# A change to a kernel

A Trainium2 kernel in raw Bass. Each change is traced through the code before it is run; then its result is given, and at the end why.

## The inputs

From the reference program:

~~~python
D_MODEL = 1024
BATCH = 1
SEQ = 256
DEPTH = 4
N_MIXERS = 3
GRID_W = 64
D_FF = 2816
NORM_EPS = 1e-6
HG_HEADS = 8
HG_DK = D_MODEL // HG_HEADS
HG_DV = D_MODEL // HG_HEADS
HG_CHUNK = 16
NA_HEADS = 16
NA_HEAD_DIM = D_MODEL // NA_HEADS
NA_WIN_R = 8
NA_WIN_C = 16
MLA_HEADS = 16
MLA_Q_LORA = 768
MLA_KV_LORA = 256
MLA_NOPE = 64
MLA_ROPE = 32
MLA_V = 64
ROPE_THETA = 10000.0
Q_BLOCK = 128
N_A = (DEPTH + 2) // 3
N_B = (DEPTH + 1) // 3
N_C = DEPTH // 3
NEG_INF = -1e30
DEPTH_2 = 2
HEAD_DIM = 64
CONV_CH = 256
CONV_K = 31
SC_CH = 256
SC_K = 3
SWA_Q_HEADS = 4
SWA_KV_HEADS = 2
WINDOW = 128
BLOCK = 128
FOX_HEADS = 4
N_BUCKETS = 32
MAX_DISTANCE = 128
N_BRANCH = 4
EPS = 1e-6
NEG_INF_2 = -1e30
SWA_COLS = (SWA_Q_HEADS + 2 * SWA_KV_HEADS) * HEAD_DIM
FOX_COLS = 3 * FOX_HEADS * HEAD_DIM + FOX_HEADS
SPLITS = tuple(int(s) for s in np.cumsum(_SIZES)[:-1])
IN_COLS = int(sum(_SIZES))
_drawn_inputs = setup_inputs
def setup_inputs(seed=0):
    out = dict(first_inputs(seed))
    for name, value in second_inputs(seed + 1).items():
        if name != "x":
            out[name + "_2"] = value
    return out
def setup_inputs(seed=0):
    import zlib
    import numpy as np
    out = dict(_drawn_inputs(seed))
    spreads = {}
    factors = {'na_q_norm': 8.0,
     'na_k_norm': 8.0,
     'mla_q_a_norm': 8.0,
     'mla_kv_a_norm': 8.0,
     'mla_q_norm': 8.0,
     'mla_k_norm': 8.0,
     'conf_dw_b_2': 4.549,
     'conf_ln_g_2': 45.752,
     'conf_ln_b_2': 113.125,
     'swa_q_norm_2': 50.442,
     'swa_k_norm_2': 56.626,
     'swa_sink_2': 200.0,
     'fox_q_norm_2': 54.164,
     'fox_k_norm_2': 58.955,
     'ffn2_norm_2': 12.257,
     'rel_bias_2': 49.096,
     'ffn1_norm_2': 8.0,
     'b_forget_2': 28.056,
     'mix_norm_2': 2.68}
    for name, (base, spread) in spreads.items():
        noise = np.random.default_rng([zlib.crc32(name.encode()), seed]).standard_normal(out[name].shape)
        drawn = base * np.exp(spread * noise) if base else spread * noise
        out[name] = __import__('jax').numpy.asarray(drawn.astype(out[name].dtype))
    for name, factor in factors.items():
        out[name] = (out[name] * factor).astype(out[name].dtype)
    return out
~~~

## The kernel

This version passes the check below. Parts that the changes do not touch are left out, as marked.

~~~python
from contextlib import ExitStack
import numpy as np
import concourse.bass as bass
from concourse import mybir
F32 = mybir.dt.float32
F32R = mybir.dt.float32r
BF16 = mybir.dt.bfloat16
U8 = mybir.dt.uint8
ACT = mybir.ActivationFunctionType
ALU = mybir.AluOpType
AX_X = mybir.AxisListType.X
P = 128
T = 256
TT = T // P
D = 1024
KC = D // P
# ... lines 17 to 21 left out
LOW = 3
# ... lines 23 to 38 left out
GRID_W = 64
NA_WIN_C = 16
# ... lines 41 to 46 left out
SWA_HEADS = 4
FOX_HEADS = 4
CONV_K = 31
# ... lines 50 to 68 left out
def _params():
    at = 0
    for name, width in (
# ... lines 72 to 74 left out
        + [(f"{n}{l}", w) for l in range(LAYERS_2) for n, w in (
            ("dw", 2 * CONV_K), ("dwb", 2), ("lng", 2), ("lnb", 2), ("sc", 2 * SC_K), ("swq", 1), ("swk", 1),
# ... lines 77 to 84 left out
def _consts():
    at = 0
    for name, width in (
        [("ident", P), ("ones", P), ("blk64", P), ("heads", 38), ("whole", 38), ("spread", 4 * P), ("r2n", 2 * P), ("n2r", 2 * P), ("blk32", P), ("rot", P)]
# ... lines 89 to 98 left out
    def up(self, sem, n=1):
        self[sem] = self.get(sem, 0) + n
        return self[sem]
    def now(self, sem):
        return self.get(sem, 0)
def build(nc, W, PRM, CST, START, RPB, XIN, OUT, TOE_ROWS, TOE):
    ctx = ExitStack()
    with ctx:
        def sb(name, shape, dt=F32):
            return ctx.enter_context(nc.sbuf_tensor(name, shape, dt))
        def sem(name):
            return ctx.enter_context(nc.semaphore(name))
        raw = sb("raw", [P, RAW, SLAB])
        high = sb("high", [P, HIGH, SLAB], F32R)
        low = sb("low", [P, LOW, SLAB], F32R)
# ... lines 114 to 120 left out
        sg = sb("sg", [P, 2, T])
        ends = sb("ends", [P, 2 * KC, T], F32R)
        oh, ol = ends[:, 0:KC, :], ends[:, KC:2 * KC, :]
        hidh = oh.rearrange("p (u a) t -> p u a t", u=4)[:, 0:2]
        hidl = oh.rearrange("p (u a) t -> p u a t", u=4)[:, 2:4]
# ... lines 126 to 144 left out
        low_ready = sem("low_ready")
# ... lines 146 to 164 left out
        vec_step = sem("vec_step")
# ... lines 166 to 171 left out
        evac = sem("evac")
        mid_done = sem("mid_done")
        sig_ready = sem("sig_ready")
# ... lines 175 to 184 left out
        tree_ready = sem("tree_ready")
        keys_ready = sem("keys_ready")
        tree_done = sem("tree_done")
        tree_taken = sem("tree_taken")
        forget_ready = sem("forget_ready")
        copied = sem("copied")
# ... lines 191 to 196 stand in the diff
        logits_ready = sem("logits_ready")
        exp_done = sem("exp_done")
        share_ready = sem("share_ready")
        p_ready = sem("p_ready")
        t_done = sem("t_done")
        pt_ready = sem("pt_ready")
# ... lines 203 to 216 left out
        ones = con("ones")
        def region(at, n=1):
            return work[:, at * KC * T:(at + n) * KC * T]
        def act3(at):
            return region(at).rearrange("p (c t) -> p c t", c=KC)
# ... lines 222 to 231 left out
        def tile_of(s, j, n=1):
            return high[:, s % HIGH, j * P:(j + n) * P], low[:, s % LOW, j * P:(j + n) * P]
# ... lines 234 to 239 left out
        hg_q, hg_qy, hg_qf = act3(0), act3(1), act3(2)
        hg_kg, hg_kx = act3(3), act3(4)
        hg_f = (act3(5), act3(6))
        hg_ad, hg_ao = act3(7), act3(8)
        hg_ks = act3(8)
        hg_v = region(9).rearrange("p (a n) -> p a n", a=TT)
        hg_sg = [hg_f[b // 2][:, 2 * (b % 2):2 * (b % 2) + 2, :] for b in range(4)]
        hg_km = act3(0)
        hg_o, hg_sq = act3(0), act3(3)
# ... lines 249 to 254 left out
        na_q, na_k = act3(0), act3(1)
        na_v = region(2).rearrange("p (a n) -> p a n", a=TT)
        na_b = region(4, 4).rearrange("p (h a r k) -> p h a r k", h=NA_HEADS, a=TT, r=4)
        ml_cq, ml_ckv, ml_sq = act3(0)[:, 0:6, :], act3(0)[:, 6:8, :], act3(1)
        ml_qn, ml_kn = act3(2), act3(5)
        ml_qr, ml_kr = act3(3)[:, 0:4, :], act3(3)[:, 4:8, :]
        ml_krr, ml_sqr, ml_krot = act3(4)[:, 0, :], act3(4)[:, 1:5, :], act3(4)[:, 5, :]
        ml_v = region(6).rearrange("p (a n) -> p a n", a=TT)
        ml_sqn = act3(7)
        br_q, br_k = act3(0)[:, 0:4, :], act3(0)[:, 4:8, :]
        br_v = region(1)[:, 0:TT * 3 * P].rearrange("p (a n) -> p a n", a=TT)
        br_conv = region(1)[:, 768:1280].rearrange("p (a t) -> p a t", a=2)
        br_sq = region(1)[:, 1280:1792].rearrange("p (a t) -> p a t", a=2)
        UPAD, SPAD = CONV_K - 1, SC_K - 1
# ... lines 269 to 273 left out
        br_m = act3(7)
# ... lines 275 to 279 left out
        x_squares = act3(2)
# ... lines 281 to 283 left out
        def _(sp):
            half = SLAB // 2
            def load(s):
                sp.wait_ge(low_ready, s - RAW + 1)
                sp.dma_start(raw[:, s % RAW, :], W[s]).then_inc(slab_loaded[s % RAW], 16)
            def load_rounds(first, end):
                with sp.Fori(first, end) as i:
                    for r in range(RAW):
                        sp.wait_ge(low_ready, i * RAW + (r - RAW + 1))
# ... lines 293 to 328 left out
        def _(pe):
# ... lines 330 to 332 left out
            def slab_in(s):
                pe.wait_ge(low_ready, s + 1)
# ... lines 335 to 357 left out
            def chunks(out, s, rhs, n_chunks=2, k_chunks=KC, first=0, wait=None):
# ... lines 359 to 370 left out
            def stats(lhs_rhs, n=T):
                b = stat_bank()
                out = b[:, :, :].rearrange("p a t -> p (a t)")[:, 0:n]
                for i, (lhs, rhs) in enumerate(lhs_rhs):
                    last = nc.tensor.matmul(out, lhs, rhs, start=(i == 0), stop=(i == len(lhs_rhs) - 1))
                last.then_inc(stat_done, 1)
# ... lines 377 to 388 left out
            def project(s, rhs=operand, **kw):
                slab_in(s)
                chunks(bank(), s, rhs, **kw).then_inc(slab_done, 1)
# ... lines 392 to 445 left out
            def ffn(s0, low_early):
                def gate(out, s):
                    return chunks(out, s, operand)
# ... lines 449 to 463 left out
                with pe.Fori(0, (FI - 1) // 2) as i:
                    for u in range(2):
                        s = s0 + 2 + 3 * u
                        pe.wait_ge(low_ready, i * TURN + (s + 1))
                        pe.wait_ge(evac, i * 4 + (base + 2 * u + 1))
                        gate(prod[0], s).then_inc(slab_done, 1)
                        pe.wait_ge(low_ready, i * TURN + (s + 2))
                        pe.wait_ge(evac, i * 4 + (base + 2 * u + 2))
                        gate(prod[1], s + 1).then_inc(slab_done, 1)
                        pe.wait_ge(low_ready, i * TURN + (s + 3))
# ... lines 474 to 482 left out
            def attention(kind, heads, scores, values):
# ... lines 484 to 488 left out
                for i in range(pairs + 3):
# ... lines 490 to 501 left out
                    if i >= 3:
                        pair = i - 3
                        if pair >= 2:
                            pe.wait_ge(ot_ready, ot_base + pair - 1)
# ... lines 506 to 519 left out
            def hg(s):
# ... lines 521 to 629 left out
                project(s + 20, mixed, wait=mix_ready)
# ... lines 631 to 682 left out
            def mla(s):
# ... lines 684 to 691 left out
                for j in range(2):
                    slab_in(s + 5 + j)
                    for u in range(2):
                        chunks(bank(), s + 5 + j, lambda k: operand(6 + k), k_chunks=2, first=8 * u).then_inc(mid_done, 1)
# ... lines 696 to 702 left out
                def rotate(sources):
                    pe.wait_ge(mix_ready, c.up(mix_ready))
# ... lines 705 to 722 left out
                for j in range(4):
                    project(s + 7 + j, k_chunks=6)
# ... lines 725 to 727 left out
                for j in range(2):
                    project(s + 11 + j, k_chunks=6)
                pe.wait_ge(sq_ready, c.up(sq_ready, 2))
                for r in range(4):
                    lengths(r, ml_sqr[:, r, :])
                    if r == 0:
                        for pair in range(2):
                            rotate([ml_qr[:, 2 * pair + i, :] for i in range(2)])
# ... lines 736 to 742 left out
            def branches(s):
# ... lines 744 to 746 left out
                for j in range(2, 4):
                    project(s + j)
                    head_sums("branches", j - 1, b)
                project(s + 4, n_chunks=1)
# ... lines 751 to 787 left out
                def branch(s, br):
                    slab_in(s)
                    for j in range(4):
                        last = chunks(bank(), s, lambda k: mixed(2 * br + k), k_chunks=2, first=4 * j)
                        if j < 3:
                            last.then_inc(mid_done, 1)
                    last.then_inc(slab_done, 1)
                project(s + 7)
                project(s + 8)
                scores(0, 2)
                project(s + 9)
                project(s + 10)
                scores(1, 4)
                turn(0)
                project(s + 11)
                project(s + 12)
# ... lines 804 to 806 left out
                project(s + 13)
                project(s + 14)
# ... lines 809 to 811 left out
                project(s + 15)
                pe.wait_ge(mix_ready, c.up(mix_ready))
                branch(s + 16, 2)
                outputs(2)
                turn(3)
                project(s + 17)
                project(s + 18)
# ... lines 819 to 836 stand in the diff
                for j in range(1, 4):
                    project(s + 32 + j, mixed)
            def br_scores(h, tt):
                tok = slice(tt * P, (tt + 1) * P)
                if h < SWA_HEADS:
# ... lines 842 to 859 left out
        def _(act):
# ... lines 861 to 863 left out
            def tables(name):
                if table[0] != name:
                    table[0] = name
                    act.preload_act_table_set(name)
            def root(width, rows=P):
                tables("natural_log_exp_and_others")
# ... lines 870 to 875 left out
            def split(s, i=None, turn=0):
                at = s if i is None else i * TURN + s
                loads = 16 * (s // RAW + 1)
                act.wait_ge(slab_loaded[s % RAW], loads if i is None else i * (16 * TURN // RAW) + loads)
                if s >= HIGH:
                    act.wait_ge(slab_done, at + (1 - HIGH))
                nc.scalar.activation(high[:, s % HIGH, :], raw[:, s % RAW, :], ACT.Copy).then_inc(high_ready, 1)
            def ahead(s, n=1):
                for j in range(s + HIGH, s + n + HIGH):
                    if j < SLABS + SPARE:
                        split(j)
# ... lines 887 to 893 left out
            def complete(gain, signal, s=None):
                for j in range(4):
# ... lines 896 to 898 left out
                    pair = slice(2 * j, 2 * j + 2)
                    last = nc.scalar.activation(x_squares[:, pair, :], x[:, pair, :], ACT.Square)
# ... lines 901 to 903 left out
            def sigmoid(out, src):
                tables("sigmoid_and_others")
                act.wait_ge(evac, c.up(evac))
                nc.scalar.activation(out, src, ACT.Sigmoid).then_inc(sig_ready, 1)
                c.up(sig_ready)
# ... lines 909 to 915 left out
            def ffn(s0, gain, toe_too=False):
                root(T)
                sigmoid(sg[:, :, :], gs[:, :, :])
# ... lines 919 to 922 left out
                with act.Fori(0, (FI - 1) // 2) as i:
                    for u in range(2):
                        act.wait_ge(evac, i * 4 + (base + 2 * u + 2))
                        nc.scalar.activation(sg[:, :, :], gs[:, :, :], ACT.Sigmoid).then_inc(sig_ready, 1)
                        for n in range(3):
                            split(s0 + 2 + 3 * u + n + HIGH, i)
                c.up(evac, 2 * FI - 1)
                c.up(sig_ready, FI - 1)
# ... lines 931 to 933 left out
            def attention(heads, kind):
                probs, probsT = buffers[kind]
                tables("natural_log_exp_and_others")
                pairs = heads // 2
                for i in range(pairs + 3):
# ... lines 939 to 950 left out
                    if i >= 3:
                        act.wait_ge(pv_done, c.up(pv_done))
                        nc.scalar.activation(oh[:, i - 3, :], stat[(i - 3) % 2][:, 0, :], ACT.Copy).then_inc(ot_high, 1)
            def hg(s, which, gain):
                b_grown, b_done = c.now(tree_ready), c.now(tree_done)
                def forget(d, b):
                    act.wait_ge(forget_ready, c.now(forget_ready))
                    sigmoid(sg[:, :, :], gs[:, :, :])
                    act.wait_ge(sig_ready, c.now(sig_ready))
# ... lines 960 to 1015 left out
                for n in range(3, 7):
                    keys(n, 1)
                    ahead(s + 13 + n)
                    sigmoid(sg[:, :, :], gs[:, :, :])
                tables("natural_log_exp_and_others")
# ... lines 1021 to 1084 left out
            def branches(s, gain, l):
# ... lines 1086 to 1097 left out
                act.wait_ge(aux_ready, c.up(aux_ready))
                nc.scalar.activation(br_l, br_cum, ACT.Exp, scale=-1.0).then_inc(act_step, 1)
                act.wait_ge(act_step, c.up(act_step))
                nc.scalar.activation(br_l, br_l, ACT.Ln, bias=con("ones", 0, 1, FOX_HEADS)).then_inc(log_ready, 1)
                c.up(evac, 1)
                skip_stat()
# ... lines 1104 to 1109 stand in the diff
                    tables("natural_log_exp_and_others")
                    for h in (2 * i, 2 * i + 1):
                        act.wait_ge(logits_ready, c.up(logits_ready))
                        st = small[:, h % 4, :]
                        for tt in range(TT):
                            last = nc.scalar.activation(probs[h % 4][:, tt, :], acc[2 * (i % 2) + h % 2][:, tt, :], ACT.Exp, bias=st[:, tt:tt + 1],
# ... lines 1116 to 1119 left out
                def scaled_shares(i):
                    for h in (2 * i, 2 * i + 1):
                        act.wait_ge(share_ready, c.up(share_ready))
                        st = small[:, h % 4, :]
                        for tt in range(TT):
                            last = nc.scalar.activation(probs[h % 4][:, tt, :], probs[h % 4][:, tt, :], ACT.Identity, scale=st[:, 6 + tt:7 + tt])
                        last.then_inc(p_ready, 1)
                def turned(i):
                    for u in range(2):
                        act.wait_ge(t_done, c.up(t_done))
                        nc.scalar.activation(probsT[u], acc[2 * (i % 2) + u][:, :, :], ACT.Copy).then_inc(pt_ready, 1)
                def output_high(i):
                    act.wait_ge(pv_done, c.up(pv_done))
                    nc.scalar.activation(oh[:, i, :], stat[i % 2][:, 0, :], ACT.Copy).then_inc(ot_high, 1)
                def gate(g):
# ... lines 1135 to 1163 stand in the diff
                output_high(2)
                gate(4)
                ahead(s + 17)
                gate(5)
                ahead(s + 18)
                output_high(3)
# ... lines 1170 to 1190 stand in the diff
                for j in range(4):
                    pair = slice(2 * j, 2 * j + 2)
                    act.wait_ge(merged, c.up(merged))
                    nc.scalar.activation(oh[:, pair, :], br_m[:, pair, :], ACT.Copy).then_inc(ot_high, 1)
                    if j == 2:
                        ahead(s + 31)
                complete(gain, evac, s + 32)
            tables("natural_log_exp_and_others")
# ... lines 1199 to 1210 left out
            for r in range(1, HIGH):
                split(r)
# ... lines 1213 to 1228 left out
        def _(dve):
# ... lines 1230 to 1233 left out
            def link(ins):
                ins.then_inc(vec_step, 1)
                dve.wait_ge(vec_step, c.up(vec_step))
            def own(ins, signal):
                ins.then_inc(signal, 1)
                dve.wait_ge(signal, c.up(signal))
# ... lines 1240 to 1247 left out
            def low_of(s, i=None):
                dve.wait_ge(high_ready, s + 1 if i is None else i * TURN + (s + 1))
                v.tensor_tensor(low[:, s % LOW, :], raw[:, s % RAW, :], high[:, s % HIGH, :].bitcast(F32),
                                ALU.subtract).then_inc(low_ready, 1)
            def lows(s, n=1):
                for j in range(s + LOW, s + n + LOW):
                    if j < SLABS + SPARE:
                        dve.wait_ge(slab_done, j + 1 - LOW)
                        low_of(j)
            def half_low(s, part, signal):
                if s >= LOW:
                    dve.wait_ge(slab_done, s + 1 - LOW)
                cols = slice(part * SLAB // 2, (part + 1) * SLAB // 2)
                v.tensor_tensor(low[:, s % LOW, cols], raw[:, s % RAW, cols], high[:, s % HIGH, cols].bitcast(F32),
                                ALU.subtract).then_inc(signal, 1)
            def variance(width, n, factor=1.0, rows=P):
# ... lines 1264 to 1266 left out
                v.tensor_scalar(var[0:rows, q, 0:width], stat[q][0:rows, :, :].rearrange("p a t -> p (a t)")[:, 0:width],
                                factor / n, factor * EPS, ALU.mult, ALU.add).then_inc(var_ready, 1)
                c.up(var_ready)
                return q
            def inverse_root(q, width, out=None, signal=None, rows=P):
# ... lines 1272 to 1276 left out
                own(v.scalar_tensor_tensor(out, t, 1.5, y, ALU.add, ALU.mult), signal or vec_step)
# ... lines 1278 to 1282 left out
            def split(src, at, n, signal, out=None):
                h, rest = out or (xh, xl)
                link(v.tensor_copy(h[:, at:at + n, :], src))
                own(v.tensor_tensor(rest[:, at:at + n, :], src, h[:, at:at + n, :].bitcast(F32), ALU.subtract), signal)
# ... lines 1287 to 1290 left out
            def token_norm(s, low_early=False):
# ... lines 1292 to 1295 left out
                link(v.tensor_tensor(x_squares[:, 0:4, :], x_squares[:, 0:4, :], x_squares[:, 4:8, :], ALU.add))
                link(v.tensor_tensor(x_squares[:, 0:2, :], x_squares[:, 0:2, :], x_squares[:, 2:4, :], ALU.add))
                v.tensor_tensor(sqsum, x_squares[:, 0, :], x_squares[:, 1, :], ALU.add).then_inc(sum_ready, 1)
                if not low_early:
                    half_low(s + 1, 1, low_ready)
# ... lines 1301 to 1305 left out
                if s + 2 >= LOW:
                    dve.wait_ge(slab_done, s + 3 - LOW)
# ... lines 1308 to 1324 left out
            def residual(s, gain):
                for j in range(4):
                    b = product(s + j)
                    pair = x[:, 2 * j:2 * j + 2, :]
                    v.tensor_tensor(pair, pair, b[:, :, :], ALU.add).then_inc(evac, 1)
# ... lines 1330 to 1337 left out
            def ffn(s0, gain, low_early, between=None):
                def gated():
                    v.tensor_tensor(sg[:, :, :], sg[:, :, :], gs[:, :, :], ALU.mult).then_inc(vec_step, 1)
                def scale_by_token():
                    v.tensor_tensor(sg[:, :, :], sg[:, :, :], over(rstd[:, :], 2), ALU.mult).then_inc(vec_step, 1)
                def split_hidden(u):
                    v.tensor_copy(hidh[:, u, :, :], hid[:, :, :]).then_inc(vec_step, 1)
# ... lines 1345 to 1349 left out
                dve.wait_ge(sig_ready, c.up(sig_ready))
                gated()
                dve.wait_ge(vec_step, c.up(vec_step))
                scale_by_token()
                lows(s0)
                dve.wait_ge(vec_step, c.up(vec_step))
                own(v.tensor_tensor(hid[:, :, :], product(s0 + 1)[:, :, :], sg[:, :, :], ALU.mult), evac)
                split_hidden(0)
                dve.wait_ge(vec_step, c.up(vec_step))
# ... lines 1359 to 1362 left out
                with dve.Fori(0, (FI - 1) // 2) as i:
                    for u in range(2):
# ... lines 1365 to 1369 left out
                        dve.wait_ge(sig_ready, i * 2 + (g0 + u + 1))
                        gated()
                        dve.wait_ge(vec_step, i * 6 + (t0 + 3 * u + 1))
                        scale_by_token()
                        low_of(s + LOW, i)
                        dve.wait_ge(vec_step, i * 6 + (t0 + 3 * u + 2))
                        dve.wait_ge(slab_done, i * TURN + (s + 2))
                        v.tensor_tensor(hid[:, :, :], prod[1][:, :, :], sg[:, :, :], ALU.mult).then_inc(evac, 1)
# ... lines 1378 to 1380 left out
                        dve.wait_ge(vec_step, i * 6 + (t0 + 3 * u + 3))
# ... lines 1382 to 1386 left out
                for j in range(4):
# ... lines 1388 to 1391 left out
                    pair = x[:, 2 * j:2 * j + 2, :]
# ... lines 1393 to 1403 left out
            def attention(heads, kind, scale=None, bias=None):
                probs, _ = buffers[kind]
                pairs = heads // 2
                def largest(h):
                    st, b = small[:, h % 4, :], acc[h % 4][:, :, :]
                    dve.wait_ge(s_done, c.up(s_done))
                    if bias is not None:
                        added = bias(h)
                        k = added.shape[-1]
                        rows = b.rearrange("p a (r k) -> p (a r) k", k=k)
                        link(v.scalar_tensor_tensor(rows, rows, scale, added, ALU.mult, ALU.add))
                    v.tensor_reduce(st[:, 0:2], b, AX_X, ALU.max, negate=True).then_inc(logits_ready, 1)
                def shares(h):
                    st = small[:, h % 4, :]
                    dve.wait_ge(exp_done, c.up(exp_done))
                    link(v.reciprocal(st[:, 6:8], st[:, 2:4]))
                    for tt in range(TT):
                        last = v.tensor_scalar(probs[h % 4][:, tt, :], probs[h % 4][:, tt, :], st[:, 6 + tt:7 + tt], None, ALU.mult)
                    last.then_inc(p_ready, 1)
# ... lines 1423 to 1432 left out
            def low_out(pair):
                dve.wait_ge(ot_high, c.up(ot_high))
                v.tensor_tensor(ol[:, pair, :], stat[pair % 2][:, 0, :], oh[:, pair, :].bitcast(F32), ALU.subtract).then_inc(ot_ready, 1)
# ... lines 1436 to 1440 left out
            def hg(s, which, gain):
# ... lines 1442 to 1444 left out
                def forget(j, d, b):
                    dve.wait_ge(sig_ready, c.now(sig_ready))
# ... lines 1447 to 1449 left out
                def queries(j, b):
                    dve.wait_ge(forget_ready, b_forget + 4 * (b // 2) + 3 + b % 2)
                    pair = slice(2 * b, 2 * b + 2)
# ... lines 1453 to 1464 left out
                def grow(n, g):
# ... lines 1466 to 1471 left out
                    dve.wait_ge(vec_step, c.now(vec_step))
# ... lines 1473 to 1478 left out
                    if half < HALVES[-1]:
# ... lines 1480 to 1486 left out
                        last.then_inc(vec_step, 1)
# ... lines 1488 to 1498 left out
                def gate(j, b):
                    scaled(gs[:, :, :], product(s + j)[:, :, :])
                    dve.wait_ge(sig_ready, c.up(sig_ready))
                    v.tensor_tensor(hg_sg[b], gs[:, :, :], sg[:, :, :], ALU.mult).then_inc(vec_step, 1)
                    c.up(vec_step)
                    lows(s + j)
                def gated_outputs(g):
                    n = TREE_STEP["out", g]
                    dve.wait_ge(vec_step, c.now(vec_step))
# ... lines 1508 to 1515 left out
                def normed_outputs(g):
                    for i in range(2):
                        b = 2 * g + i
                        pair = slice(2 * b, 2 * b + 2)
# ... lines 1520 to 1524 left out
                        v.tensor_tensor(ol[:, pair, :], hg_o[:, pair, :], oh[:, pair, :].bitcast(F32), ALU.subtract).then_inc(mix_ready, 2)
# ... lines 1526 to 1565 left out
            def na(s, gain):
                token_norm(s)
                def pair(out, m):
# ... lines 1569 to 1592 left out
            def mla(s, gain):
# ... lines 1594 to 1620 left out
                def rotation(src, dst, n):
# ... lines 1622 to 1625 left out
                    link(v.tensor_tensor(sg[:, 0:n, :], src, over(con("cos"), n), ALU.mult))
                    link(v.tensor_tensor(dst, gs[:, 0:n, :], sg[:, 0:n, :], ALU.add))
# ... lines 1628 to 1637 left out
                rotation(ml_kr[:, 0:1, :], act3(4)[:, 5:6, :], 1)
# ... lines 1639 to 1646 left out
                for j in range(2):
                    v.tensor_scalar(ml_qr[:, 2 * j:2 * j + 2, :], ml_qr[:, 2 * j:2 * j + 2, :], par("mla_qr"), None, ALU.mult).then_inc(mix_ready, 1)
                dve.wait_ge(mix_ready, c.up(mix_ready, 2))
                for j in range(2):
                    rotation(ml_qr[:, 2 * j:2 * j + 2, :], ml_qr[:, 2 * j:2 * j + 2, :], 2)
                for r in range(4):
                    last = lengths(False, r)
                    own(last, norm_ready if r == 3 else vec_step)
                attention(MLA_HEADS, "mla")
                residual(s + 13, gain)
            def branches(s, l, gain):
                token_norm(s)
                pads = (br_u[:, :, 0:UPAD], br_t[:, :, 0:SPAD])
                for pad in pads:
                    v.memset(pad, 0.0).then_inc(vec_step, 1)
                    c.up(vec_step)
# ... lines 1663 to 1676 left out
                link(v.tensor_scalar(br_x, br_x, par(f"bf{l}", 0, 1, FOX_HEADS), None, ALU.add))
# ... lines 1678 to 1681 left out
                link(v.tensor_tensor_scan(br_l, con("ones", 0, 1, FOX_HEADS).to_broadcast([FOX_HEADS, T]), br_x, 0.0, ALU.mult, ALU.add))
                v.tensor_scalar(br_cum, br_l, 8.0, None, ALU.mult).then_inc(vec_step, 1)
                c.up(vec_step)
                own(v.tensor_scalar(br_ncum, br_l, -8.0, None, ALU.mult), norm_ready)
                def largest(i):
                    for h in (2 * i, 2 * i + 1):
                        st, mx, b = small[:, h % 4, :], small[:, 4 + h % 4, 0:2], acc[2 * (i % 2) + h % 2][:, :, :]
                        added = backwards(toe[:, :, h, :]) if h < SWA_HEADS else con("fxmask").rearrange("p (a t) -> p a t", a=TT)
                        dve.wait_ge(s_done, c.up(s_done))
                        link(v.scalar_tensor_tensor(b, b, 64 ** -0.5, added, ALU.mult, ALU.add))
                        if h < SWA_HEADS:
                            link(v.tensor_reduce(mx, b, AX_X, ALU.max))
                            v.tensor_scalar(st[:, 0:2], mx, par(f"sink{l}", h), -1.0, ALU.max, ALU.mult).then_inc(logits_ready, 1)
                        else:
                            v.tensor_reduce(st[:, 0:2], b, AX_X, ALU.max, negate=True).then_inc(logits_ready, 1)
                def shares(i):
                    for h in (2 * i, 2 * i + 1):
                        st = small[:, h % 4, :]
                        dve.wait_ge(exp_done, c.up(exp_done))
                        if h < SWA_HEADS:
                            link(v.tensor_tensor(st[:, 2:4], st[:, 2:4], st[:, 4:6], ALU.add))
                        v.reciprocal(st[:, 6:8], st[:, 2:4]).then_inc(share_ready, 1)
                def tap(out, src, w, k, first_bias=None, chunks=2):
                    for i in range(chunks):
                        shifted = src[:, i, k:k + T]
                        weight = w(i, k)
                        if k == 0:
                            last = v.tensor_scalar(out[:, i, :], shifted, weight, first_bias(i) if first_bias else 0.0,
                                                   ALU.mult, ALU.add)
                        else:
                            last = v.scalar_tensor_tensor(out[:, i, :], shifted, weight, out[:, i, :], ALU.mult, ALU.add)
                    return last
                taps_done = [0]
                def taps(n):
                    for k in range(taps_done[0], taps_done[0] + n):
                        last = tap(br_conv, br_u, lambda i, k: par(f"dw{l}", i * CONV_K + k), k, lambda i: par(f"dwb{l}", i), 1)
                        if k < CONV_K - 1:
                            link(last)
                        else:
                            own(last, mix_ready)
                    taps_done[0] += n
                scaled(gs[:, :, :], product(s + 7)[:, :, :])
                dve.wait_ge(sig_ready, c.up(sig_ready))
# ... lines 1725 to 1750 stand in the diff
                    for j in range(4):
# ... lines 1752 to 1804 stand in the diff
                for i in range(2):
                    last = v.scalar_tensor_tensor(br_conv[:, i, :], stat[q][:, 0, :], -1.0 / (2 * P), br_conv[:, i, :], ALU.mult, ALU.add)
                    if i == 0:
# ... lines 1808 to 1829 stand in the diff
                for j in range(4):
                    pair = slice(2 * j, 2 * j + 2)
                    dve.wait_ge(ot_high, c.up(ot_high))
                    v.tensor_tensor(ol[:, pair, :], br_m[:, pair, :], oh[:, pair, :].bitcast(F32), ALU.subtract).then_inc(mix_ready, 2)
                    c.up(mix_ready, 2)
                residual(s + 32, gain)
# ... lines 1836 to 1852 left out
            half_low(0, 1, low_ready)
            def tables_of_start():
# ... lines 1855 to 1859 left out
                link(v.tensor_tensor(rest, lbt[:, n:2 * n], lbt[:, 2 * n:3 * n], ALU.add))
                link(v.tensor_tensor(rest, rest, lbt[:, 3 * n:4 * n], ALU.add))
                link(v.tensor_tensor(whole, rest, lbt[:, 0:n], ALU.add))
# ... lines 1863 to 1865 left out
                link(v.tensor_scalar(oml[:, :, :], lbs[:, :, :], -1.0, 1.0, ALU.mult, ALU.add))
                link(v.tensor_scalar(noml[:, :, :], lbs[:, :, :], -1.0, None, ALU.add))
# ... lines 1868 to 1883 left out
        def _(pool):
            pool.wait_ge(start_loaded, 16)
            pool.wait_ge(toe_loaded, 16 * TT)
            for tt in range(TT):
                nc.gpsimd.tensor_tensor(toe[:, tt, :, :], toe[:, tt, :, :],
                                        over(start_const[:, SWMASK + tt * T:SWMASK + (tt + 1) * T], SWA_HEADS),
                                        ALU.add).then_inc(toe_masked, 1)
            pool.wait_ge(consts_loaded, 16)
            pool.wait_ge(bias_loaded, 16 * 16)
            for h in range(NA_HEADS):
                b = na_b[:, h].rearrange("p a r k -> p (a r) k")
                nc.gpsimd.tensor_tensor(b, b, over(con("namask"), 4 * TT), ALU.add).then_inc(bias_masked, 1)
            steps = 0
            for l in range(LAYERS_2):
                s = STAGES[LAYERS_1 + l][1]
                pool.wait_ge(low_ready, s + 8 + LOW + 1)
                out = br_conv[:, 1, :]
                nc.gpsimd.tensor_scalar(out, br_u[:, 1, 0:T], par(f"dw{l}", CONV_K), par(f"dwb{l}", 1), ALU.mult, ALU.add).then_inc(pool_step, 1)
                steps += 1
                for k in range(1, CONV_K):
                    nc.gpsimd.tensor_scalar(br_tap, br_u[:, 1, k:k + T], par(f"dw{l}", CONV_K + k), None, ALU.mult).then_inc(pool_step, 1)
                    steps += 1
                    pool.wait_ge(pool_step, steps)
                    ins = nc.gpsimd.tensor_tensor(out, out, br_tap, ALU.add)
                    if k < CONV_K - 1:
                        ins.then_inc(pool_step, 1)
                        steps += 1
# ... lines 1911 to 1916 stand in the diff
def fill(stream, s, blocks):
    at = 0
    for b in blocks:
        stream[s, :, at:at + b.shape[1]] = b
        at += b.shape[1]
# ... lines 1922 to 1941 left out
def constants():
# ... lines 1943 to 1950 left out
    put("ones", np.ones((P, P)))
    put("blk64", (i[:, None] // 64 == i[None] // 64) * 1.0)
    put("heads", (i[:, None] // 64 + 6 == np.arange(38)[None]) * 1.0)
    put("whole", (np.arange(38)[None] // 2 == 3) * np.ones((P, 1)))
# ... lines 1955 to 1971 left out
    first = np.clip(cols - NA_WIN_C // 2, 0, GRID_W - NA_WIN_C)
    inside = (cols[None] >= first[:, None]) & (cols[None] < first[:, None] + NA_WIN_C)
# ... lines 1974 to 1997 left out
def layout(z):
# ... lines 1999 to 2007 left out
    for layer, (s1, sm, s2) in enumerate(STAGES):
# ... lines 2009 to 2021 left out
        if kind == "hg":
            a = HG_LAYERS.index(layer)
            q, zf, zb, i, g = np.split(z["hg_w_in"][a], 5, axis=1)
# ... lines 2025 to 2116 left out
~~~

## The check

Each version is built for the chip and then run in the instruction-level simulator with its race detector on. The run must end, and the outputs must be finite and agree with the reference within bounds. A version can fail by a data race, a semaphore race, a deadlock, NaN or inf, wrong values, a read of memory that it has not written, or a refusal by the build. The simulator fills memory that was never written with NaN and refuses most reads of bytes that still belong to an earlier tile. The race detector takes semaphore waits and drains, with what follows from them, as order. Queue order serves between TensorE's matmuls and transposes, except in the row-tile case below; on another engine it does not order a compute instruction's write after an earlier compute instruction's read, whatever the distance. It also counts as data races, when nothing orders them, two engines on one PSUM bank and 32-partition quadrant, reads included; two matmuls from different row tiles of one tiling mode into one bank and quadrant; and two Pool instructions in which different Q7 cores both read or both write the same 16 partitions, the cores being counted from each operand's start partition. A wait on an engine's compute instruction covers its earlier compute instructions. Most reads of SBUF or PSUM bytes last written under another tensor's name are refused, padding included.

## Change 1, to the kernel above

~~~diff
--- before.py
+++ after.py
@@ -191,6 +191,7 @@
         mix_taken = sem("mix_taken")
         mix_ready = sem("mix_ready")
         merged = sem("merged")
+        added = sem("added")
         pool_step = sem("pool_step")
         conv_ready = sem("conv_ready")
         s_done = sem("s_done")
@@ -819,18 +820,16 @@
                 outputs(3)
                 for j in range(19, 25):
                     project(s + j)
+                pe.wait_ge(mix_ready, c.up(mix_ready))
+                pe.wait_ge(conv_ready, c.up(conv_ready))
+                stats([(ones, br_conv[:, i, :]) for i in range(2)])
                 for br in range(2):
                     pe.wait_ge(ot_ready, ot_base + 2 * br + 2)
                     branch(s + 25 + br, br)
-                project(s + 27)
-                pe.wait_ge(mix_ready, c.up(mix_ready))
-                pe.wait_ge(conv_ready, c.up(conv_ready))
-                stats([(ones, br_conv[:, i, :]) for i in range(2)])
-                project(s + 28)
                 pe.wait_ge(sq_ready, c.up(sq_ready))
                 stats([(ones, br_sq[:, i, :]) for i in range(2)])
-                project(s + 29)
-                project(s + 30)
+                for j in range(27, 31):
+                    project(s + j)
                 pe.wait_ge(mix_ready, c.up(mix_ready))
                 branch(s + 31, 3)
                 project(s + 32, mixed, wait=mix_ready)
@@ -1104,6 +1103,7 @@
                 c.up(evac, 2)
                 sigmoid(sg[:, :, :], gs[:, :, :])
                 ahead(s + 7, 2)
+                tables("natural_log_exp_and_others")
                 c.up(evac, 4)
                 probs, probsT = buffers["branches"]
                 def exponents(i):
@@ -1135,29 +1135,28 @@
                     at = 8 * (0, 1, 2, 0)[g // 4] + 2 * (g % 4)
                     sigmoid(br_g[:, at:at + 2, :], (gs, hid)[g % 2][:, :, :])
                 exponents(0)
-                ahead(s + 9)
                 scaled_shares(0)
-                ahead(s + 10)
+                ahead(s + 9, 2)
                 turned(0)
                 exponents(1)
-                ahead(s + 11)
                 scaled_shares(1)
-                gate(0)
-                ahead(s + 12)
+                ahead(s + 11, 2)
                 turned(1)
                 output_high(0)
                 exponents(2)
+                scaled_shares(2)
+                ahead(s + 13)
+                gate(0)
                 gate(1)
-                ahead(s + 13)
-                scaled_shares(2)
-                gate(2)
+                tables("natural_log_exp_and_others")
                 ahead(s + 14)
                 turned(2)
                 output_high(1)
                 exponents(3)
+                scaled_shares(3)
+                ahead(s + 15)
+                gate(2)
                 gate(3)
-                ahead(s + 15)
-                scaled_shares(3)
                 c.up(evac, 4)
                 ahead(s + 16)
                 turned(3)
@@ -1170,21 +1169,21 @@
                 for g in range(6, 12):
                     gate(g)
                     ahead(s + 13 + g)
-                c.up(evac, 8)
-                ahead(s + 25, 2)
-                gate(12)
-                ahead(s + 27)
                 skip_stat()
                 act.wait_ge(aux_ready, c.up(aux_ready))
                 square(br_sq, br_conv)
-                gate(13)
-                ahead(s + 28)
+                c.up(evac, 8)
+                ahead(s + 25, 2)
                 root(T)
-                gate(14)
-                ahead(s + 29)
+                gate(12)
+                ahead(s + 27)
                 act.wait_ge(aux_ready, c.up(aux_ready))
                 nc.scalar.activation(sg[:, :, :], br_conv, ACT.Sigmoid).then_inc(sig_ready, 1)
                 c.up(sig_ready)
+                gate(13)
+                ahead(s + 28)
+                gate(14)
+                ahead(s + 29)
                 gate(15)
                 ahead(s + 30)
                 c.up(evac, 4)
@@ -1725,26 +1724,26 @@
                 link(v.tensor_tensor(sg[:, :, :], sg[:, :, :], over(rstd[:, :], 2), ALU.mult))
                 lows(s + 7)
                 own(v.tensor_tensor(br_u[:, :, UPAD:UPAD + T], product(s + 8)[:, :, :], sg[:, :, :], ALU.mult), evac)
-                lows(s + 8)
                 dve.wait_ge(toe_loaded, 16 * (TT + 1 + l))
                 largest(0)
+                lows(s + 8)
+                shares(0)
                 scaled(hid[:, :, :], product(s + 9)[:, :, :])
                 link(v.tensor_tensor(hid[:, :, :], hid[:, :, :], over(rstd[:, :], 2), ALU.mult))
                 lows(s + 9)
-                shares(0)
-                taps(1)
+                taps(4)
                 own(v.tensor_tensor(br_t[:, :, SPAD:SPAD + T], product(s + 10)[:, :, :], hid[:, :, :], ALU.mult), evac)
+                largest(1)
                 lows(s + 10)
-                largest(1)
+                shares(1)
                 scaled(br_sb, product(s + 11)[:, :, :])
                 lows(s + 11)
-                shares(1)
-                taps(2)
+                taps(4)
                 sigmoids = c.now(sig_ready)
                 c.up(sig_ready, 16)
                 def gate(s, g):
                     if g >= 2:
-                        dve.wait_ge(sig_ready, sigmoids + g - 1)
+                        dve.wait_ge(sig_ready, sigmoids + (g if g == 15 else g - 1))
                     scaled((gs, hid)[g % 2][:, :, :], product(s)[:, :, :])
                 def branch(s, at, gates, first=False, last=False):
                     dve.wait_ge(sig_ready, sigmoids + gates)
@@ -1752,53 +1751,45 @@
                         b = product(None if j < 3 else s)
                         g = br_g[:, 8 * at + 2 * j:8 * at + 2 * j + 2, :]
                         pair = br_m[:, 2 * j:2 * j + 2, :]
-                        if first:
-                            own(v.tensor_tensor(pair, b[:, :, :], g, ALU.mult), evac)
-                        else:
-                            own(v.tensor_tensor(sg[:, :, :], b[:, :, :], g, ALU.mult), evac)
-                            own(v.tensor_tensor(pair, pair, sg[:, :, :], ALU.add), merged if last else vec_step)
+                        own(v.tensor_tensor(pair if first else g, b[:, :, :], g, ALU.mult), evac)
+                        if last:
+                            dve.wait_ge(added, 2 * l + 2)
+                            own(v.tensor_tensor(pair, pair, g, ALU.add), merged)
                 gate(s + 12, 0)
+                largest(2)
                 lows(s + 12)
-                largest(2)
+                shares(2)
                 gate(s + 13, 1)
+                low_out(0)
                 lows(s + 13)
-                shares(2)
-                low_out(0)
                 for k in range(SC_K):
                     link(tap(br_sc, br_t, lambda i, k: par(f"sc{l}", i * SC_K + k), k))
                 gate(s + 14, 2)
+                largest(3)
                 lows(s + 14)
+                shares(3)
                 link(v.tensor_tensor(br_sc, br_sc, br_sb, ALU.mult))
+                gate(s + 15, 3)
                 split(br_sc, 4, 2, mix_ready, (oh, ol))
-                largest(3)
-                gate(s + 15, 3)
+                low_out(1)
                 lows(s + 15)
-                shares(3)
-                low_out(1)
-                taps(1)
                 branch(s + 16, 0, 4, first=True)
                 lows(s + 16)
                 gate(s + 17, 4)
+                low_out(2)
                 lows(s + 17)
-                low_out(2)
-                taps(3)
+                taps(4)
                 gate(s + 18, 5)
                 lows(s + 18)
-                taps(3)
+                taps(4)
                 gate(s + 19, 6)
+                low_out(3)
                 lows(s + 19)
-                low_out(3)
-                taps(3)
+                taps(4)
                 for g in range(7, 12):
                     gate(s + 13 + g, g)
                     lows(s + 13 + g)
-                    taps(3)
-                for br in range(2):
-                    branch(s + 25 + br, 1 + br, 8 + 4 * br)
-                    lows(s + 25 + br)
-                gate(s + 27, 12)
-                lows(s + 27)
-                taps(3)
+                    taps(min(4, CONV_K - taps_done[0]))
                 q = n_stat[0] % 2
                 n_stat[0] += 1
                 dve.wait_ge(stat_done, c.up(stat_done))
@@ -1808,22 +1799,28 @@
                         link(last)
                 own(last, var_ready)
                 own(v.memset(small[:, 0, 0:1], 0.0), aux_ready)
-                gate(s + 28, 13)
-                lows(s + 28)
+                for br in range(2):
+                    branch(s + 25 + br, 1 + br, 8 + 4 * br)
+                    lows(s + 25 + br)
                 q = variance(T, 2 * P)
                 c.up(sq_ready)
-                gate(s + 29, 14)
+                gate(s + 27, 12)
                 y = inverse_root(q, T)
                 link(v.tensor_tensor(br_conv, br_conv, over(y, 2), ALU.mult))
                 for i in range(2):
                     last = v.tensor_scalar(br_conv[:, i, :], br_conv[:, i, :], par(f"lng{l}", i), par(f"lnb{l}", i), ALU.mult, ALU.add)
                 own(last, aux_ready)
+                lows(s + 27)
+                gate(s + 28, 13)
+                dve.wait_ge(sig_ready, sigmoids + 14)
+                link(v.tensor_tensor(br_conv, br_conv, sg[:, :, :], ALU.mult))
+                split(br_conv, 6, 2, mix_ready, (oh, ol))
+                lows(s + 28)
+                gate(s + 29, 14)
                 lows(s + 29)
                 gate(s + 30, 15)
-                dve.wait_ge(sig_ready, sigmoids + 16)
-                link(v.tensor_tensor(br_conv, br_conv, sg[:, :, :], ALU.mult))
-                split(br_conv, 6, 2, mix_ready, (oh, ol))
                 lows(s + 30)
+                c.up(sig_ready)
                 c.up(sig_ready)
                 branch(s + 31, 0, 17, last=True)
                 lows(s + 31)
@@ -1911,6 +1908,11 @@
                         pool.wait_ge(pool_step, steps)
                     else:
                         ins.then_inc(conv_ready, 1)
+                for br in (1, 2):
+                    pool.wait_ge(low_ready, s + 24 + br + LOW + 1)
+                    if br == 2:
+                        pool.wait_ge(added, 2 * l + 1)
+                    nc.gpsimd.tensor_tensor(br_m, br_m, act3(4 + br), ALU.add).then_inc(added, 1)
 def tiles(w, k_chunks, width=P):
     K, N = w.shape
     return w.reshape(k_chunks, P, N // width, width).transpose(2, 0, 1, 3)
~~~

### Trace

1. Hunks in order.
- New semaphore `added`.
- PE: `stats` over `br_conv` moves before branches 25 and 26. The `br_sq` stats follow them, then projects 27 to 30.
- ACT: a table preload is added. Exponents, shares, gates and `ahead` calls are reordered.
- ACT tail: the square moves up, and `root(T)` goes before gate 12. The `sg` sigmoid goes between gates 12 and 13.
- DVE front: `largest`, `shares`, `lows` and `taps` are reordered, and the `gate` wait becomes `g if g == 15 else g - 1`.
- DVE `branch` writes the product into `g` in place. Only the last branch adds, after `added`.
- DVE tail: the mean moves before branches 25/26, the `br_conv` split moves after gate 13, and one `c.up(sig_ready)` line is added.
- Pool: two adds `br_m += act3(4 + br)`, each signalling `added`.

2. Stat bank reuse. `outputs(3)` fills `stat[1]`, which `low_out(3)` and `output_high(3)` read. The waits on `ot_ready` now come after the first `stats`. Can PE overwrite a bank still being read? PE first waits `mix_ready`, raised by the last tap. Tap counts are 4, 4, then 4, 4, 4 after slabs 17, 18, 19, giving 20. In the g loop come 4, 4, 3, 0, 0, giving 31. The last tap is thus at g = 9, later on DVE than `low_out(3)`, which itself waited `ot_high`. That wait closes it. `taps(0)` runs no iteration and touches no `last`.

3. Attention reordering. `shares(0)` follows `lows(s + 8)`, with exponents 0 first on ACT. ACT `ahead(s + 9, 2)` needs `slab_done` s+11, that is project 10, whose bank and lows are freed by DVE work not waiting on `turned(0)`. `shares(1)` waits for exponents 1 after `turned(0)`, which needs PE `turn(0)`, fed by scaled shares 0. `ahead(s + 11, 2)` needs project 12, whose low half comes from `lows(s + 9)`. No cycle shows in the printed lines. PE lines 804-806 and 809-811 are left out.

4. Gates 0 to 3. `gate(s + 14, 2)` waits `sigmoids + 1`, met by ACT gate 0, which sits after `scaled_shares(2)`. `largest(3)` follows, and ACT reaches exponents 3 after gate 1. `gate(s + 15, 3)` waits `sigmoids + 2`, already given. `branch(s + 16, 0, 4)` waits 4, given by gate 3 before `ahead(s + 16)`. Those waits are all met.

5. Pool adds. For br = 1 Pool waits `low_ready` at s+24+1+3+1 = s+29. `lows(s + 25)` makes slab s+28 and raises the count to s+29, after `branch(s + 25)` whose writes are waited on by `own`. For br = 2 the value is s+30, from `lows(s + 26)`, plus `added` ≥ 2l+1. DVE adds into `br_m` only after `added` ≥ 2l+2. With two layers the totals are 2 and 4. Operands are SBUF fp32, legal for Pool. The definition of `br_g` is left out, so whether `act3(5)` and `act3(6)` are its groups 1 and 2 cannot be read. Gates 12 to 15 write group 0 only, already consumed by branch 16.

6. ACT tail against DVE tail. ACT order of `sig_ready` increments after the base: gates 0 to 12 give 13, the `sg` sigmoid 14, gate 13 gives 15, gate 14 gives 16, gate 15 gives 17. DVE waits: g = 13 needs gate 11 to have read `hid`, count 12, and waits 12. The `sg` product waits 14. g = 14 needs gate 12, count 13, and waits 13. g = 15 needs gate 13, count 15, and waits 15. `branch(s + 31, 0, 17, last=True)` waits 17. All exact. The raw `ACT.Sigmoid` on `br_conv` follows `gate(12)`, which selected the sigmoid set after `root(T)`, so the table is right. ACT `evac` bookkeeping stays gate 11, plus 8, gate 12, in DVE order.

7. `br_conv` chain. Mean, then `aux_ready`, ACT square, `sq_ready`, PE stats after branch 26, DVE `variance`, ACT `root`, then `aux_ready` again before the sigmoid. ACT's square precedes `ahead(s + 25, 2)`, which needs the branches, so PE and DVE can proceed. No cycle here.

8. The DVE bookkeeping of `sig_ready`. Before the change: `c.up(sig_ready, 16)`, then one `c.up(sig_ready)` near branch 31, so 17 in all, equal to ACT's 16 gates plus one `sg` sigmoid. After the change the tail reads `lows(s + 30)`, `c.up(sig_ready)`, `c.up(sig_ready)`, `branch(...)`. Does anything remove the extra one? The hunk counts agree: 22 old lines and 28 new, with the single `c.up` kept as context and a second added. The number of ACT sigmoids is still 17. `sigmoids` is fixed before these calls, so waits inside `branches` are unaffected. DVE's record ends at base+18 while the semaphore ends at base+17.

9. Next use of that record. After the mixer comes an FFN: `STAGES` unpacks `(s1, sm, s2)`. ACT `ffn` does `sigmoid(sg, gs)` once, bringing the semaphore to base+18. DVE `ffn` does `dve.wait_ge(sig_ready, c.up(sig_ready))`, which is base+19. Could the next sigmoid supply it? In the ACT loop it follows `act.wait_ge(evac, i * 4 + (base + 2 * u + 2))`, so it needs DVE's later evacuations. The first `hid` evacuation, `own(v.tensor_tensor(hid..., product(s0 + 1)...), evac)`, and the next `gs` sit behind the blocked DVE wait. DVE waits for a second sigmoid, ACT for a second round of evacuation, and PE for its banks.

10. Forecast. The stat bank, Pool add and gate waits hold as far as they are printed. The doubled `c.up(sig_ready)` makes DVE wait in the FFN after the first branches layer for a value one above what ACT can give, on every schedule. The run should stop there.

Verdict before the run: it deadlocks (chance of passing: 4 in 100).

### Result

The version deadlocked.

~~~text
DeadlockException: Deadlock detected!
simulate(): machine quiescent with 20 timeline(s) still parked — deadlock:
  core 0 I-11594: parked on SemWait { wait: SyncWait { sync_type: semaphore, id: 104, ant_name: Some("low_ready"), wait_mode: sem_ge_reg, wait_value: None, wait_reg: Some("PE_tmp_11590") }, receive_overhead_ns: 12 }
  core 0 I-16839: parked on SemWait { wait: SyncWait { sync_type: semaphore, id: 131, ant_name: Some("evac"), wait_mode: sem_ge_reg, wait_value: None, wait_reg: Some("Activation_tmp_16836") }, receive_overhead_ns: 8 }
  core 0 I-21037: parked on SemWait { wait: SyncWait { sync_type: semaphore, id: 133, ant_name: Some("sig_ready"), wait_mode: sem_ge_imm, wait_value: Some(143), wait_reg: None }, receive_overhead_ns: 7 }
  core 0 I-22149: parked on SemWait { wait: SyncWait { sync_type: semaphore, id: 104, ant_name: Some("low_ready"), wait_mode: sem_ge_imm, wait_value: Some(492), wait_reg: None }, receive_overhead_ns: 35 }
[cut]
~~~

## Trying a fix

Step 8 found the doubled `c.up(sig_ready)`, and step 9 its effect: I-21037, likely the vector wait, wants `sig_ready` 143, one above supply; I-16839 holds ACT on `evac`, I-11594 PE on `low_ready`. The message is cut. A repair must remove the added line, restoring 17.

~~~diff
--- before.py
+++ after.py
@@ -1822,5 +1822,4 @@
                 lows(s + 30)
                 c.up(sig_ready)
-                c.up(sig_ready)
                 branch(s + 31, 0, 17, last=True)
                 lows(s + 31)
~~~

The record then rises by 16 and 1, matching 16 gates and one `sg` sigmoid, so the FFN's first wait meets its own sigmoid. The waits of 12 to 17 use `sigmoids` and do not move. No instruction is added. The remaining risk is a fault that the deadlock hid: wrong values from the placement of `br_g` against `act3(5)` and `act3(6)`, or a race in the second layer. The printed orders look closed, which outweighs it. Chance of passing: 92 in 100.

The patched version passed the check.

The pass confirms that one recorded increment too many caused the deadlock, and shows no race behind it under the simulator; the patched version was not run on a chip. The patch cures the count, adds no order and gives up no part of the change. "A repair must remove the added line" is too strong: `c.up(sig_ready, 15)` in place of `c.up(sig_ready, 16)` records the same total. The FFN's place after the mixer rests on left-out lines.

## Why change 1 failed

An at-least wait can pass only if increments that add up to its value are made, which follows from the code and the message. Before the change the single `c.up(sig_ready)` near branch 31 kept DVE's record equal to ACT's. The Trainium skill's page on debugging hangs lists unsatisfiable semaphore waits as a cause, so a chip would be expected to hang too.

The trace in hindsight. Steps 8 and 9 decided it, and the pass bears out their count.

Step 1 undercounts on ACT: the diff adds two `tables("natural_log_exp_and_others")` calls, not one, which does not bear on the deadlock. Step 9 is off on one engine: "PE for its banks". The message parks PE on `low_ready`, for low halves that are also behind DVE's wait.

Step 3 left PE lines 804-806 and 809-811 open, and step 5 left the place of `br_g` open. The patched version keeps both and passes, which settles them for the check. The tap count of 31 and the gate waits of steps 4 and 6 recount correctly.

To carry over. When a reordering moves hand-kept semaphore bookkeeping, total each engine's recorded count against the real increments by the end of the block. Fixed-base waits inside it can all hold while the next block's first wait is one too high.
